# A change to a kernel

A Trainium2 kernel in raw Bass. Each change is traced through the code before it is run; then its result is given, and at the end why.

## The inputs

From the reference program:

~~~python
D_MODEL = 2048
BATCH = 1
SEQ = 256
DEPTH = 1
CHUNK = 64
MIX_WIDTH = D_MODEL
RET_HEADS = 4
RET_DIM = MIX_WIDTH // 2 // RET_HEADS
RET_WIDTH = RET_HEADS * RET_DIM
ATT_Q_HEADS = 16
ATT_KV_HEADS = 2
ATT_GROUP = ATT_Q_HEADS // ATT_KV_HEADS
ATT_DIM = (MIX_WIDTH - RET_WIDTH) // ATT_Q_HEADS
ATT_WIDTH = ATT_Q_HEADS * ATT_DIM
ATT_KV_WIDTH = ATT_KV_HEADS * ATT_DIM
WINDOW = 128
WINDOW_CHUNKS = WINDOW // CHUNK
D_FF = 5632
CONV_WIDTH = 3
RET_ROT_BASE = 10000.0
EPS = 1e-6
IN_WIDTH = 4 * RET_WIDTH + ATT_WIDTH + 2 * ATT_KV_WIDTH
N_MOD = 6
kernel_name = "hybrid_retention_swa_convglu_adaln"
_drawn_inputs = setup_inputs
def setup_inputs(seed: int = 0) -> dict:
    key = jax.random.key(seed)
    ks = jax.random.split(key, 20)
    f32 = jnp.float32
    n = lambda k, shape, s: jax.random.normal(k, shape, f32) * s
    return {
        "x": n(ks[0], (BATCH, SEQ, D_MODEL), 1.0),
        "c": n(ks[1], (BATCH, D_MODEL), 1.0),
        "w_ada": n(ks[2], (DEPTH, D_MODEL, N_MOD * D_MODEL), 0.5 * D_MODEL ** -0.5),
        "b_ada": n(ks[3], (DEPTH, N_MOD * D_MODEL), 0.02),
        "g_mix": 1.0 + n(ks[4], (DEPTH, D_MODEL), 0.05),
        "w_in": n(ks[5], (DEPTH, D_MODEL, IN_WIDTH), D_MODEL ** -0.5),
        "b_in": n(ks[6], (DEPTH, IN_WIDTH), 0.02),
        "sinks": n(ks[7], (DEPTH, ATT_Q_HEADS), 1.0),
        "w_out": n(ks[8], (DEPTH, MIX_WIDTH, D_MODEL), MIX_WIDTH ** -0.5),
        "g_ffn": 1.0 + n(ks[9], (DEPTH, D_MODEL), 0.05),
        "w_up": n(ks[10], (DEPTH, D_MODEL, 2 * D_FF), D_MODEL ** -0.5),
        "w_conv": n(ks[11], (DEPTH, CONV_WIDTH, D_FF), CONV_WIDTH ** -0.5),
        "b_conv": n(ks[12], (DEPTH, D_FF), 0.02),
        "w_down": n(ks[13], (DEPTH, D_FF, D_MODEL), D_FF ** -0.5),
        "w_final_ada": n(ks[14], (D_MODEL, 2 * D_MODEL), 0.5 * D_MODEL ** -0.5),
        "b_final_ada": n(ks[15], (2 * D_MODEL,), 0.02),
        "g_final": 1.0 + n(ks[16], (D_MODEL,), 0.05),
    }
def setup_inputs(seed=0):
    import zlib
    import numpy as np
    out = dict(_drawn_inputs(seed))
    spreads = {}
    factors = {'g_mix': 4.289, 'b_in': 6.597, 'sinks': 8.0, 'g_ffn': 3.695, 'b_conv': 8.0}
    for name, (base, spread) in spreads.items():
        noise = np.random.default_rng([zlib.crc32(name.encode()), seed]).standard_normal(out[name].shape)
        drawn = base * np.exp(spread * noise) if base else spread * noise
        out[name] = __import__('jax').numpy.asarray(drawn.astype(out[name].dtype))
    for name, factor in factors.items():
        out[name] = (out[name] * factor).astype(out[name].dtype)
    return out
~~~

## The kernel

This version passes the check below. Parts that the changes do not touch are left out, as marked.

~~~python
from contextlib import ExitStack
import numpy as np
import concourse.bass as bass
from concourse import mybir
F32 = mybir.dt.float32
F32R = mybir.dt.float32r
ALU = mybir.AluOpType
ACT = mybir.ActivationFunctionType
P = 128
D, S, FF = 2048, 256, 5632
CHUNK = 64
KT = D // P
TT = S // P
RH, RD = 4, 256
AH, AKV, AD = 16, 2, 64
FT = FF // P
EPS = 1e-6
GW = 1024
RING = 4
COL_RQ, COL_RK, COL_RV, COL_RG, COL_AQ, COL_AK = (i * GW for i in range(6))
AKV_W = 2 * AKV * AD
AK_TILES = GW // AKV_W
FRONT = 7
AQ_STEPS = [FRONT * (k // 4) + (0, 1, 3, 4)[k % 4] for k in range(KT)]
RQA_STEPS = [FRONT * (r // 2) + (2, 5)[r % 2] for r in range(KT // 2)]
AK_STEPS = [FRONT * n + 6 for n in range(4)]
STEP_RQB = 4 * FRONT
STEP_RK, STEP_RV, STEP_RG, STEP_WO0, STEP_WO1, STEP_UP = (STEP_RQB + KT // 2 + KT * i for i in range(6))
HEAD_BANK = (5, 6, 7, 4)
UG = FF // (GW // 2)
STEP_DN = STEP_UP + UG * KT
STEPS = STEP_DN + 2 * FT
LOOP = 8
ADA_PAIRS = 4
JOB_SH2, JOB_SC2, JOB_GT1, JOB_GT2, JOB_FSC, JOB_FSH = 4, 6, 8, 10, 12, 14
JOBS = 16
# ... lines 37 to 43 stand in the diff
    with ctx:
        def sb(name, shape, dt=F32):
            return ctx.enter_context(nc.sbuf_tensor(name, shape, dt))
        def sem(name):
            return ctx.enter_context(nc.semaphore(name))
        raw = sb("raw", [P, RING, 2 * GW])
        whi = sb("whi", [P, RING, GW], F32R)
        wlo = sb("wlo", [P, RING, GW], F32R)
# ... lines 52 to 55 left out
        xb = sb("xb", [P, TT, D])
        gate = sb("gate", [P, D])
        arena = sb("arena", [P, 12288])
        ident = sb("ident", [P, P])
# ... lines 60 to 64 left out
        conv_col = sb("conv_col", [P, 2 * FT])
        conv_col2 = sb("conv_col2", [P, 2 * FT + 10])
# ... lines 67 to 69 left out
        ssq = sb("ssq", [P, 16])
        rstd = sb("rstd", [P, 8])
        smx = sb("smx", [P, 6, 16])
        aqT = arena[:, 0:2048].rearrange("p (i s) -> p i s", s=S)
# ... lines 74 to 81 stand in the diff
        qT = arena[:, 6400:8448].rearrange("p (h e s) -> p h e s", e=2, s=S)
        kT = arena[:, 8448:10496].rearrange("p (h e s) -> p h e s", e=2, s=S)
# ... lines 84 to 90 stand in the diff
        v_sb = xb[:, 0, :].rearrange("p (t e) -> p t e", t=TT)
        g_sb = gate[:, :].rearrange("p (t e) -> p t e", t=TT)
        xn1 = raw[:, 2:4, :]
        xn = arena[:, 0:4096].rearrange("p (t n) -> p t n", t=TT)
        actT = arena[:, 0:FT * S]
        glu_tmp = arena[:, FT * S:FT * S + 4 * S].rearrange("p (i s) -> p i s", s=S)
        g_fin = acc[:, 2:4, :].rearrange("p a n -> p (a n)")
        res1_tmp, res2_tmp = (a.rearrange("p i s -> p (i s)") for a in (mod_tmp, glu_tmp[:, 0:2, :]))
        ps = ctx.enter_context(nc.psum_tensor("ps", [P, 8, 512], F32))
# ... lines 100 to 113 left out
        step_done = sem("step_done")
# ... lines 115 to 117 left out
        ada_rows = sem("ada_rows")
# ... lines 119 to 134 left out
        aq_ready = sem("aq_ready")
        k2_ready = sem("k2_ready")
        vt_ps = sem("vt_ps")
        av_ready = sem("av_ready")
        rq_raw = sem("rq_raw")
        rk_raw = sem("rk_raw")
        rot_done = sem("rot_done")
        sc_ps = sem("sc_ps")
        sc_done = sem("sc_done")
# ... lines 144 to 146 left out
        p_norm = sem("p_norm")
        pt_ps = sem("pt_ps")
        pt_done = sem("pt_done")
        pt_used = sem("pt_used")
        att_ready = sem("att_ready")
# ... lines 152 to 219 left out
        def _(sp):
# ... lines 221 to 228 left out
            sp.dma_start(ident[:, :], eye[:, :]).then_inc(rows_in, 16)
# ... lines 230 to 234 left out
            sp.dma_start(rows[0:FT, 2, 0:P], w_conv[0, 2].rearrange("(k p) -> k p", p=P)).then_inc(rows_in, 16)
            sp.dma_start(rows[FT:2 * FT, 2, 0:P], b_conv[0].rearrange("(k p) -> k p", p=P)).then_inc(rows_in, 16)
# ... lines 237 to 240 left out
            def load_step(step, src, k):
                if step % 2 == 0 and step >= 2 * RING:
                    sp.wait_ge(lo_ready, step - 2 * RING + 2)
                sp.dma_start(raw_of(step).rearrange("p (k n) -> p k n", k=k), src).then_inc(raw_in[raw_slot(step)], 16)
# ... lines 245 to 278 left out
            with sp.Fori(0, UG) as g:
                with sp.Fori(0, 2) as half:
                    for i in range(4):
                        sp.wait_ge(lo_ready, g * KT + half * LOOP + (STEP_UP - LOOP + 2 * (i + 1)))
                        slot = raw_slot(STEP_UP + 2 * i)
                        for j in range(2):
                            sp.dma_start(raw[:, slot:slot + 1, j * GW:(j + 1) * GW].rearrange("p a (b n) -> p a b n", b=2),
                                         w_up_k[:, bass.ds(half * LOOP + (2 * i + j), 1), :, bass.ds(g * 512, 512)])\
                                .then_inc(raw_in[slot], 16)
            w_dn_k = w_down[0].rearrange("(k p) n -> p k n", p=P)
            def down_turn(turn, k0, group, slots):
                for n, i in enumerate(slots):
                    sp.wait_ge(lo_ready, turn * LOOP + (STEP_DN - LOOP + 2 * (i + 1)))
                    slot = raw_slot(STEP_DN + 2 * i)
                    sp.dma_start(raw[:, slot, :].rearrange("p (k n) -> p k n", k=2),
                                 w_dn_k[:, bass.ds(k0 + 2 * n, 2), group * GW:(group + 1) * GW])\
                        .then_inc(raw_in[slot], 16)
# ... lines 296 to 310 left out
            sp.wait_ge(stored, 16 * 2 * TT)
        @block.gpsimd
        def _(pool):
# ... lines 314 to 316 left out
            def column(job):
                if job < JOB_SH2:
                    return job * 512
                part = {JOB_SH2: 3 * D, JOB_SC2: 4 * D, JOB_GT1: 2 * D, JOB_GT2: 5 * D, JOB_FSC: D, JOB_FSH: 0}
# ... lines 321 to 338 left out
            def load_unit(job, k, slot):
                col, dst = column(job), ada_of_slot(slot).rearrange("p (a n) -> p a n", a=1)
                if job < JOB_SH2:
                    src = ada_2k[:, bass.ds(k, 1), :, col:col + 512]
                    dst = dst.rearrange("p a (s n) -> p a s n", s=2)
                else:
                    src = (ada_k if job < JOB_FSC else fin_k)[:, bass.ds(k, 1), col:col + GW]
                pool.dma_start(dst, src).then_inc(ada_in[slot], 16)
# ... lines 347 to 355 left out
            def mixed_units():
                for u, (job, k, _) in enumerate(MIXED):
                    if u < RING:
                        pool.wait_ge(ada_pe, PAIRS * JOB_SH2 - RING + u // 2 + 1)
# ... lines 360 to 362 left out
            def slot_free(u):
                job, k, on_pe = MIXED[u]
                if on_pe:
                    pool.wait_ge(ada_pe, PAIRS * JOB_SH2 + k // 2 + 1)
# ... lines 367 to 406 left out
        def _(act):
            def hi(step):
                act.wait_ge(raw_in[raw_slot(step)], raw_value(step))
                if step >= RING:
                    act.wait_ge(step_done, step - RING + 1)
                nc.scalar.activation(whi[:, step % RING, :], raw_of(step), ACT.Copy).then_inc(hi_ready, 1)
            def hi_turn(i, step0, steps):
                if i % 2 == 0:
                    act.wait_ge(raw_in[raw_slot(step0 + i)], steps * (4 if step0 < STEP_DN else 2) + raw_value(step0 + i))
                act.wait_ge(step_done, steps + (step0 + i - RING + 1))
                nc.scalar.activation(whi[:, i % RING, :], raw_of(step0 + i),
                                     ACT.Copy).then_inc(hi_ready, 1)
# ... lines 419 to 421 left out
            def modulate(k, kind, src, tmp_base, h_base):
                if k >= 2:
                    act.wait_ge(hlo_ready, h_base + k - 1)
                nc.scalar.activation(mod_tmp[:, k % 2, :], src, ACT.Identity, scale=mod_col[:, kind, k:k + 1],
                                     bias=mod_col[:, kind + 1, k:k + 1]).then_inc(tmp_ready, 1)
                act.wait_ge(tmp_ready, tmp_base + k + 1)
                nc.scalar.activation(hhi[:, k, :], mod_tmp[:, k % 2, :], ACT.Copy).then_inc(hhi_ready, 1)
# ... lines 429 to 436 left out
            nc.scalar.activation(c_pad[:, :, 0], c_act[:, :], ACT.Copy).then_inc(cact_ready, 1)
            act.wait_ge(x_in, 32)
            sink = arena[:, 6400:8448]
            for t in range(TT):
# ... lines 441 to 443 left out
            root(1, TT)
            for b in range(0, 8, 2):
                act.wait_ge(xt_ps, b + 1)
                nc.scalar.activation(xT[:, 2 * b:2 * b + 2, :].rearrange("p k s -> p (k s)"), ps[:, x_bank(b), :],
                                     ACT.Copy).then_inc(xt_even, 1)
# ... lines 449 to 453 left out
                for k in range(4 * job, 4 * job + 4):
                    modulate(k, 0, xT[:, k, :], 0, 0)
                hi_group(FRONT * job, 3, FRONT + 3 if job < 3 else FRONT)
# ... lines 457 to 464 stand in the diff
                    for e in range(2):
# ... lines 466 to 478 stand in the diff
                for i in range(8 * part, 8 * part + 8):
                    pt = (p0, p1)[i % 2][:, i // 2, :]
                    nc.scalar.activation(pt, pt, ACT.Exp, bias=smx[:, 2, i:i + 1], scale=AD ** -0.5,
                                         accum_out=smx[:, 3, i:i + 1]).then_inc(exp_done, 1)
                if part:
                    nc.scalar.activation(smx[:, 4, :], smx[:, 4, :], ACT.Exp).then_inc(esink, 1)
            def normalise(batch, part):
                act.wait_ge(den_ready, batch + 1)
                for i in range(4 * part, 4 * part + 4):
                    pt = (p0, p1)[i % 2][:, i // 2, :]
                    nc.scalar.activation(pt, pt, ACT.Copy, scale=smx[:, 5, i:i + 1]).then_inc(p_norm, 1)
            def att_tile(n):
                act.wait_ge(pt_used, 2 * n + 2)
                nc.scalar.activation(aqT[:, n, :], ps[:, 2 + (n % 2 if n >= 4 else 0), 0:S], ACT.Copy).then_inc(att_ready, 1)
# ... lines 493 to 501 stand in the diff
                    i = 2 * h + t
                    if i >= 2:
                        act.wait_ge(o_ssq, i - 1)
                    nc.scalar.activation(mod_tmp[:, t, :], ps[:, 4 + h, t * RD:(t + 1) * RD], ACT.Square,
                                         accum_out=ssq[:, i:i + 1]).then_inc(o_ssq, 1)
            def mix_hi(b):
                act.wait_ge(mixt_ps, b + 1)
                nc.scalar.activation(hhi[:, 2 * b:2 * b + 2, :].rearrange("p k s -> p (k s)"), ps[:, 4 + b, :],
                                     ACT.Copy).then_inc(hhi_ready, 1)
            for p in range(STEP_WO0 - STEP_RQB):
                hi(STEP_RQB + p)
# ... lines 513 to 542 stand in the diff
                if 51 <= p < 55:
                    i = p - 51
                    act.wait_ge(att_ready, 2 * i + 2)
                    nc.scalar.activation(hhi[:, 8 + 2 * i:10 + 2 * i, :], aqT[:, 2 * i:2 * i + 2, :], ACT.Copy)\
                        .then_inc(hhi_ready, 1)
            for i in range(KT):
# ... lines 549 to 551 left out
                elif i == 4:
                    for t in range(TT):
# ... lines 554 to 556 left out
                elif i in (8, 9):
# ... lines 558 to 561 left out
            def gate_out(n, blocks, bank0):
                for i, b in enumerate(blocks):
                    act.wait_ge(gt_ps, n + i + 1)
                    nc.scalar.activation(gate[:, b * 512:(b + 1) * 512], ps[:, bank0 + i, :], ACT.Copy).then_inc(gt_ready, 1)
            def squares(n, part, done, sink):
                act.wait_ge(part, n + 1)
# ... lines 568 to 572 left out
            sink = arena[:, 4352:4864]
            for i in range(KT):
# ... lines 575 to 577 left out
                elif i in (6, 8, 10, 12):
# ... lines 579 to 586 left out
            for b in range(4):
                cb = slice(b * 512, (b + 1) * 512)
                nc.scalar.activation(xn[:, 1, cb], xb[:, 1, cb], ACT.Copy, scale=rstd[:, 1:2]).then_inc(xn2_act, 1)
# ... lines 590 to 594 left out
            def glu_linear(slot, tile, src):
                nc.scalar.activation(slot, src, ACT.Identity, scale=conv_col2[:, bass.ds(tile, 1)],
                                     bias=conv_col2[:, bass.ds(tile + FT, 1)]).then_inc(glu_lin, 1)
            def glu_act(slot, tile):
                act.wait_ge(glu_conv, tile * 2 + 2)
                nc.scalar.activation(slot, slot, ACT.Silu).then_inc(glu_silu, 1)
# ... lines 601 to 611 left out
            def down_turn(turn, tile0, tile_of=None):
                for i in range(LOOP):
                    hi_turn(i, STEP_DN, turn * LOOP)
                    tile = tile0 + i if tile_of is None else tile_of(i)
                    nc.scalar.activation(hhi[:, i, :], actT[:, bass.ds(tile * S, S)], ACT.Copy).then_inc(hhi_ready, 1)
            act.wait_ge(glu_done, FT - 4 + 1)
            down_turn(0, 0)
            act.wait_ge(step_done, STEP_DN)
# ... lines 620 to 628 left out
            act.wait_ge(glu_done, FT + 1)
# ... lines 630 to 634 left out
            with act.Fori(7, 11) as turn:
                down_turn(turn, turn * LOOP - FT)
            for n in range(4, 8):
                squares(n, x2_part, x2_ssq, sink)
            root(4, TT)
        @block.vector
        def _(dve):
# ... lines 642 to 646 left out
            def lo(step):
                dve.wait_ge(hi_ready, step + 1)
                nc.vector.tensor_tensor(wlo[:, step % RING, :], raw_of(step), whi[:, step % RING, :],
                                        ALU.subtract).then_inc(lo_ready, 1)
            def lo_turn(i, step0, steps):
                dve.wait_ge(hi_ready, steps + (step0 + i + 1))
                nc.vector.tensor_tensor(wlo[:, i % RING, :], raw_of(step0 + i),
                                        whi[:, i % RING, :], ALU.subtract).then_inc(lo_ready, 1)
            def ada_row(a, w, c_col):
                nc.vector.scalar_tensor_tensor(a, w, c_col, a, ALU.mult, ALU.add).then_inc(ada_acc, 1)
# ... lines 657 to 660 left out
                if rows_before(job) + k:
                    dve.wait_ge(ada_acc, rows_before(job) + k)
                ada_row(acc[:, acc_of(job), :], ada_of_slot(ada_slot(job, k)), c_act[:, k:k + 1])
            def pe_rows(job):
# ... lines 665 to 671 stand in the diff
                dve.wait_ge(ada_in[i], job * 64 + turn * 16 + ada_value(JOB_GT2, 0) - 64 * JOB_GT2)
                dve.wait_ge(ada_acc, rows_before(job) + turn * RING + i)
                ada_row(acc[:, bass.ds(buf, 1), :], ada_raw[:, i:i + 1, :], c_act[:, bass.ds(turn * RING + i, 1)])
            def mod_cols(job, bank, col0):
                dve.wait_ge(ada_red, job + 1)
                parts = mod_parts(job)
                for n, (kind, k, count, cols) in enumerate(parts):
                    src = ps[:, bank, col0:col0 + 8][:, cols]
                    dst = mod_col[:, kind, k:k + count]
                    if kind % 2:
                        ins = nc.vector.tensor_copy(dst, src)
                    else:
                        ins = nc.vector.scalar_tensor_tensor(dst, src, 1.0, g_col[:, kind // 2, k:k + count],
                                                             ALU.add, ALU.mult)
# ... lines 686 to 693 left out
            def rstd_of(dst, src, n):
                link(nc.vector.tensor_scalar(dst, src, 1.0 / n, EPS, ALU.mult, ALU.add))
# ... lines 696 to 699 left out
            for t in range(TT):
# ... lines 701 to 707 left out
            for dst, col, count in ((g_col[:, :, :].rearrange("p i k -> p (i k)"), 0, 2 * KT), (conv_col[:, :], 32, 2 * FT),
# ... lines 709 to 725 left out
            def values_out():
                dve.wait_ge(const_in, 16 * 2)
                dve.wait_ge(vt_ps, 1)
                nc.vector.tensor_copy(av.rearrange("p t d -> p (t d)"), ps[:, 2, 0:2 * P]).then_inc(av_ready, 1)
            def rotate(dst, raw_done, n, i):
                ev, od = dst[:, :, 0, :], dst[:, :, 1, :]
                cos, sin = (cs[:, j:j + 1, :].broadcast_to([P, RH, S]) for j in range(2))
                if i == 0:
                    dve.wait_ge(raw_done, 2 * RH)
                    dve.wait_ge(late_in, 16 * 2)
                    if n:
                        dve.wait_ge(rot_done, n)
                    ins = nc.vector.tensor_tensor(rot_tmp[:, 0], od, sin, ALU.mult)
                elif i == 1:
                    ins = nc.vector.tensor_tensor(rot_tmp[:, 1], ev, sin, ALU.mult)
                elif i == 2:
                    dve.wait_ge(rot_done, n + 2)
                    ins = nc.vector.tensor_tensor(ev, ev, cos, ALU.mult)
                elif i == 3:
                    ins = nc.vector.tensor_tensor(od, od, cos, ALU.mult)
                elif i == 4:
                    dve.wait_ge(rot_done, n + 3)
                    ins = nc.vector.tensor_tensor(ev, ev, rot_tmp[:, 0], ALU.subtract)
                else:
                    dve.wait_ge(rot_done, n + 4)
                    ins = nc.vector.tensor_tensor(od, od, rot_tmp[:, 1], ALU.add)
                ins.then_inc(rot_done, 1)
            def scores_out(batch, i):
                t, n = i % 2, 16 * batch + i
                dve.wait_ge(sc_ps, n - t + 2)
                pt, mk = ((p0, mask[:, 0:P]), (p1, mask[:, P:P + S]))[t]
                nc.vector.tensor_tensor_reduce(pt[:, i // 2, :], ps[:, i // 2 % 3, t * S:t * S + (1 + t) * P], mk, 1.0, -3e38,
                                               ALU.add, ALU.max, smx[:, 0, i:i + 1]).then_inc(sc_done, 1)
            def maxima(batch):
                dve.wait_ge(sc_done, 16 * batch + 16)
                sk = sink_b[:, 8 * batch:8 * batch + 8].rearrange("p (h a) -> p h a", a=1).broadcast_to([P, 8, 2])
                def pair(r):
                    return smx[:, r, :].rearrange("p (h a) -> p h a", a=2)
                link(nc.vector.scalar_tensor_tensor(pair(1), pair(0), AD ** -0.5, sk, ALU.mult, ALU.max))
                nc.vector.tensor_scalar(smx[:, 2, :], smx[:, 1, :], -1.0, None, ALU.mult).then_inc(nm_ready, 1)
                nc.vector.tensor_tensor(pair(4), sk, pair(1), ALU.subtract).then_inc(nm_ready, 1)
            def denominators(batch):
                dve.wait_ge(exp_done, 16 * batch + 16)
                dve.wait_ge(esink, batch + 1)
                link(nc.vector.tensor_tensor(smx[:, 5, :], smx[:, 3, :], smx[:, 4, :], ALU.add))
                nc.vector.reciprocal(smx[:, 5, :], smx[:, 5, :]).then_inc(den_ready, 1)
            def att_lo(i):
# ... lines 773 to 817 stand in the diff
                elif p in (47, 49, 51, 53):
                    h = (p - 47) // 2
                    dve.wait_ge(dec_in, 16)
                    dve.wait_ge(st_ps, h + 1)
# ... lines 822 to 827 left out
            for i in range(KT):
                lo(STEP_WO0 + i)
                if i == 2:
                    dve.wait_ge(step_done, STEP_WO0)
                    for n in range(4):
                        t, b = n // 2, n % 2
                        nc.vector.tensor_tensor(g_sb[:, t, b * 512:(b + 1) * 512], ps[:, n, :],
                                                gate[:, GW + b * 512:GW + (b + 1) * 512], ALU.add).then_inc(g_raw, 1)
                elif i == 3:
                    dve.wait_ge(o_ssq, 8)
                    rstd_of(rstd[:, 0:8], ssq[:, 0:8], RD)
                elif i in (5, 6):
# ... lines 840 to 846 left out
                elif i in (9, 10):
# ... lines 848 to 852 left out
                for _ in range(units_at(STEP_WO0 - STEP_RQB + i)):
                    unit(units)
                    units += 1
            def residual(n, bank0, part, gt_base, res_tmp):
# ... lines 857 to 860 left out
                nc.vector.tensor_tensor(xs, xs, res_tmp, ALU.add).then_inc(part, 1)
                dve.wait_ge(part, n + 1)
# ... lines 863 to 872 left out
            for n in range(4, 8):
                dve.wait_ge(*((out_ps, n - 3) if n < 7 else (step_done, STEP_UP)))
                residual(n, 4, x1_part, 0, res1_tmp)
            def total_rstd(done):
                dve.wait_ge(done, 8)
                s = ssq[:, 8:16].rearrange("p (g t b) -> p t g b", g=2, t=2)
                half = ssq[:, 0:4].rearrange("p (t b) -> p t b", t=2)
# ... lines 880 to 896 left out
            def taps(tile, bank_tiles, slot, bank):
                dve.wait_ge(glu_lin, bank_tiles)
                for d in (1, 2):
                    if d == 2:
                        dve.wait_ge(glu_conv, tile * 2 + 1)
                    nc.vector.scalar_tensor_tensor(slot(d), bank(d), conv_col[:, bass.ds(tile + (2 - d) * FT, 1)], slot(d),
                                                   ALU.mult, ALU.add).then_inc(glu_conv, 1)
# ... lines 904 to 906 left out
            def up_pair(pair, with_ada):
                with dve.Fori(0, 2) as q:
                    with dve.Fori(0, 2) as half:
# ... lines 910 to 918 left out
                        for m in range(2):
                            glu_product(pair * 8 + q * 4 + half * 2 + m, glu_tmp[:, bass.ds(half * 2 + m, 1), :],
                                        ps[:, bass.ds(half - q * 4 + 6, 1), m * S:(m + 1) * S]).then_inc(glu_done, 1)
# ... lines 922 to 951 left out
            dve.wait_ge(step_done, STEP_DN + FT)
# ... lines 953 to 958 left out
            for b in range(4):
                dve.wait_ge(fsc_ps, b + 1)
                g = g_fin[:, b * 512:(b + 1) * 512]
                nc.vector.scalar_tensor_tensor(g, ps[:, b, :], 1.0, g, ALU.add, ALU.mult).then_inc(fin_scale, 1)
# ... lines 963 to 968 left out
            for n in range(4, 8):
                dve.wait_ge(*((out_ps, n) if n < 7 else (step_done, STEPS)))
# ... lines 971 to 975 left out
            for t in range(TT):
                for q in range(2):
# ... lines 978 to 980 left out
                    if q == 0:
                        nc.vector.scalar_tensor_tensor(blocks, blocks, rstd[:, t:t + 1], ps[:, 0:2, :],
                                                       ALU.mult, ALU.add).then_inc(y_ready, 1)
                    else:
                        link(nc.vector.scalar_tensor_tensor(xs, xs, rstd[:, t:t + 1], g_fin[:, GW:D], ALU.mult, ALU.mult))
                        nc.vector.tensor_tensor(blocks, blocks, ps[:, 2:4, :], ALU.add).then_inc(y_ready, 1)
        @block.tensor
        def _(pe):
            def passes(out_ap, lhs, rhs, start, skip):
                nc.tensor.matmul(out_ap, lhs[0], rhs[0], start=start, stop=False, skip_group_check=skip)
                nc.tensor.matmul(out_ap, lhs[0], rhs[1], start=False, stop=False, skip_group_check=skip)
                return nc.tensor.matmul(out_ap, lhs[1], rhs[0], start=False, stop=True, skip_group_check=skip)
            def columns(slot, k, start, bank_of, cols=None, order=range(4), free=None):
                for b in order:
                    if free and free[b]:
                        pe.wait_ge(*free[b])
                    for m in (2 * b, 2 * b + 1):
                        c0 = cols(m) if cols else slice(m * P, (m + 1) * P)
                        last = passes(bank_of(b)[:, (m % 2) * S:(m % 2 + 1) * S],
                                      (whi[:, slot, c0], wlo[:, slot, c0]), (hhi[:, k, :], hlo[:, k, :]),
                                      start and m % 2 == 0, True)
                last.then_inc(step_done, 1)
            def tokens(slot, k, start, bank0, order=range(4), free=None, final=False):
                for n in order:
# ... lines 1005 to 1008 left out
                    last = passes(ps[:, bank0 + n, :], (hhi[:, k, ts], hlo[:, k, ts]),
                                  (whi[:, slot, cb], wlo[:, slot, cb]), start, True)
                    if final and n < 3:
                        last.then_inc(out_ps, 1)
                last.then_inc(step_done, 1)
            def sum_columns(job, bank, col0):
                if job <= JOB_SH2:
                    pe.wait_ge(ada_rows, job + 1)
                else:
                    pe.wait_ge(ada_acc, rows_before(job + 1))
                for i in range(4 if job <= JOB_SH2 else 0):
                    last = nc.tensor.matmul(ps[:, bank, col0 + 2 * i:col0 + 2 * i + 2],
                                            acc[:, acc_of(job), i * P:(i + 1) * P], pick[:, :], start=True, stop=True)
                for i in range(0 if job <= JOB_SH2 else 8):
                    last = nc.tensor.matmul(ps[:, bank, col0 + i:col0 + i + 1], acc[:, acc_of(job), i * P:(i + 1) * P],
                                            ones[:, 0:1], start=True, stop=True)
                last.then_inc(ada_red, 1)
            def sum_rows(job, bank0, done):
                pe.wait_ge(ada_acc, rows_before(job + 1))
                for b in range(2):
                    nc.tensor.matmul(ps[:, bank0 + b, :], ones[:, :], acc[:, acc_of(job), b * 512:(b + 1) * 512],
                                     start=True, stop=True).then_inc(done, 1)
# ... lines 1031 to 1040 stand in the diff
                    pe.wait_ge(ada_in[slot], ada_value(job, k))
                    for b in range(2):
                        row = 32 * (2 * j + b)
                        last = nc.tensor.matmul(ps[row:row + 32, bank, :], c_pad[:, k, :],
                                                ada_of_slot(slot)[:, b * 512:(b + 1) * 512],
                                                start=n == 0, stop=True, skip_group_check=True)
                last.then_inc(ada_pe, 1)
# ... lines 1048 to 1051 left out
            pe.wait_ge(xn_ready, TT)
            for k in range(KT):
                if k == 14:
                    pe.wait_ge(xt_even, 1)
                for t in range(TT):
                    c0 = (k % 2) * S + t * P
                    last = nc.tensor.transpose(ps[:, x_bank(k // 2), c0:c0 + P], xn1[:, t, k * P:(k + 1) * P], ident[:, :])
                if k % 2:
                    last.then_inc(xt_ps, 1)
            pe.wait_ge(xt_even, 4)
            pe.wait_ge(xt_odd, 4)
            for col, n, src in ((0, 2 * KT, rows[0:2 * KT, 0, 0:P]), (32, 2 * FT, rows[0:2 * FT, 1, 0:P]),
                                (128, 2 * FT + 10, rows[0:2 * FT + 10, 2, 0:P]), (256, 8, rows[0:8, 3, 0:RD:2]),
                                (264, 8, rows[0:8, 3, 1:RD:2])):
                nc.tensor.transpose(ps[:, 4, col:col + n], src, ident[0:n, 0:n]).then_inc(cols_ps, 1)
            def keys_values(n):
                pe.wait_ge(lo_ready, AK_STEPS[n] + 1)
                slot = AK_STEPS[n] % RING
                for i in range(AK_TILES):
# ... lines 1071 to 1077 stand in the diff
                ada_pair(0, n)
            pe.wait_ge(ones_ready, 6)
            def split_dims(m):
                return slice((m // 2) * RD + m % 2, (m // 2 + 1) * RD, 2)
            def two_heads(step, k0, heads, free=None):
                pe.wait_ge(lo_ready, step + 1)
                slot = step % RING
                for h in heads:
                    if free and h == heads[-1]:
                        pe.wait_ge(*free)
                    for kk in range(2):
                        for e in range(2):
                            first = kk * (GW // 2) + (h - heads[0]) * RD
                            c = slice(first + e, first + RD, 2)
                            last = passes(ps[:, HEAD_BANK[h], e * S:(e + 1) * S], (whi[:, slot, c], wlo[:, slot, c]),
                                          (hhi[:, k0 + kk, :], hlo[:, k0 + kk, :]), k0 + kk + e == 0, True)
                last.then_inc(step_done, 1)
# ... lines 1095 to 1101 stand in the diff
                if job:
                    keys_values(job - 1)
                k = 4 * job
# ... lines 1105 to 1110 left out
                two_heads(RQA_STEPS[2 * job], k, (0, 1))
# ... lines 1112 to 1120 left out
                two_heads(RQA_STEPS[2 * job + 1], k + 2, (0, 1))
            keys_values(3)
            def att_scores(batch, i):
                n, h, t = 16 * batch + i, i // 2, i % 2
                if i >= 6 and t == 0:
                    pe.wait_ge(sc_done, n - 4)
                half = slice(AD * (h % 2), AD * (h % 2 + 1))
                nc.tensor.matmul(ps[:, i // 2 % 3, t * S:t * S + (1 + t) * P], aqT[half, 4 * batch + h // 2, t * P:(t + 1) * P],
                                 k2[half, batch, 0:(1 + t) * P], start=True, stop=True).then_inc(sc_ps, 1)
            def att_values(batch, h):
                n = 8 * batch + h
# ... lines 1132 to 1156 stand in the diff
                    for e in range(2):
                        last = nc.tensor.matmul(o, kT[:, h, e, m * P:(m + 1) * P], qT[:, h, e, cols],
                                                start=m == 0 and e == 0, stop=e == 1, skip_group_check=True)
                last.then_inc(st_ps, 1)
            def ret_values(h):
                pe.wait_ge(st_ready, h + 1)
                v0, v1 = (v_sb[:, t, h * RD:(h + 1) * RD] for t in range(TT))
# ... lines 1164 to 1168 left out
            freed = {STEP_RK: [(rq_raw, 2 * h + 2) for h in range(RH)],
                     STEP_RV: [(rk_raw, 2 * HEAD_BANK.index(4 + n) + 2) for n in range(4)],
                     STEP_RG: [(mod_ready, 6), (pt_done, 16), (att_ready, 7), (att_ready, 8)]}
            pe.wait_ge(mod_ready, 4)
            for p in range(STEP_WO0 - STEP_RQB):
# ... lines 1174 to 1180 stand in the diff
                        columns(step % RING, k, k == 0, lambda b: ps[:, HEAD_BANK[b], :], split_dims, order, freed.get(step))
                    elif step < STEP_RG:
                        tokens(step % RING, k, k == 0, 4, order, freed.get(step))
                    else:
# ... lines 1185 to 1214 stand in the diff
                elif p in (44, 46, 48, 50):
                    if p == 44:
                        pe.wait_ge(rot_done, 12)
                        pe.wait_ge(v_ready, 4)
                    ret_scores((p - 44) // 2)
                elif p in (49, 51, 53, 55):
                    ret_values((p - 49) // 2)
            for i in range(KT):
# ... lines 1223 to 1226 left out
                if i in (5, 6):
                    for b in (2 * (i - 5), 2 * (i - 5) + 1):
                        pe.wait_ge(mix_ready, 2 * b + 2)
                        for j in range(4):
                            k, t = 2 * b + j // 2, j % 2
                            last = nc.tensor.transpose(ps[:, 4 + b, j * P:(j + 1) * P], g_sb[:, t, k * P:(k + 1) * P],
                                                       ident[:, :])
                        last.then_inc(mixt_ps, 1)
# ... lines 1235 to 1244 left out
            def x_tiles(k0):
# ... lines 1246 to 1250 left out
                for k in (k0, k0 + 1):
                    for t in range(TT):
                        c0 = (k % 2) * S + t * P
                        last = nc.tensor.transpose(ps[:, (k // 2) % 4, c0:c0 + P], xn[:, t, k * P:(k + 1) * P], ident[:, :])
                    last.then_inc(xn2_ps, 1)
# ... lines 1256 to 1276 left out
            pe.wait_ge(glu_done, FT - 4 + 1)
            down_turn(0, 0, lambda i: 0)
            down_turn(1, None, lambda i: 0)
            pe.wait_ge(glu_done, FT + 1)
# ... lines 1281 to 1328 left out
~~~

## The check

Each version is built for the chip and then run in the instruction-level simulator with its race detector on. The run must end, and the outputs must be finite and agree with the reference within bounds. A version can fail by a data race, a semaphore race, a deadlock, NaN or inf, wrong values, a read of memory that it has not written, or a refusal by the build. The simulator fills memory that was never written with NaN and refuses most reads of bytes that still belong to an earlier tile.

## Change 1, to the kernel above

~~~diff
--- before.py
+++ after.py
@@ -37,7 +37,8 @@
 JOB_DVE = JOB_SH2 + 1
 MIXED = [(JOB_DVE + n // KT, n % KT, False) if i < 4 else (JOB_SH2, 2 * g + i - 4, True)
          for g in range(KT // 2) for i, n in enumerate([4 * g, 4 * g + 1, 4 * g + 2, 4 * g + 3, 0, 0])]
-PAIR_AT = [4 * n + 1 for n in range(KT // 2)]
+PAIR_AT = (2, 4, 7, 11, 15, 19, 23, 27)
+AQ_BANK, AK_BANK, ADA_BANK = (0, 1, 2, 4), 3, 3
 def build(nc, x, c, w_ada, b_ada, g_mix, w_in, b_in, sinks, w_out, g_ffn, w_up, w_conv, b_conv,
           w_down, w_final_ada, b_final_ada, g_final, rot, decay, masks, eye, out):
     ctx = ExitStack()
@@ -74,8 +75,8 @@
         k2 = arena[:, 2048:2560].rearrange("p (i s) -> p i s", s=S)
         av = arena[:, 2560:2816].rearrange("p (t d) -> p t d", d=P)
         cs = arena[:, 2816:3328].rearrange("p (i s) -> p i s", s=S)
-        p0 = arena[:, 3328:4352].rearrange("p (h k) -> p h k", k=P)
-        p1 = arena[:, 4352:6400].rearrange("p (h k) -> p h k", k=S)
+        probs = arena[:, 3328:6400].rearrange("p (h k) -> p h k", k=P + S)
+        p0, p1 = probs[:, :, 0:P], probs[:, :, P:P + S]
         dec = arena[:, 3328:4864].rearrange("p (h k) -> p h k", k=384)
         sT = arena[:, 4864:6400].rearrange("p (h k) -> p h k", k=384)
         rows = arena[:, 3328:3328 + 4 * 256].rearrange("p (i n) -> p i n", n=256)
@@ -84,7 +85,7 @@
         ada_more = [arena[:, c:c + GW] for c in (0, GW, 4352, 4352 + GW)]
         xT = arena[:, 6400:10496].rearrange("p (k s) -> p k s", s=S)
         mask = arena[:, 10496:10880]
-        pT = arena[:, 10880:11520].rearrange("p (i k) -> p i k", k=320)
+        pT = probs[:, :, 0:320]
         avT = arena[:, 11520:11520 + S]
         mod_tmp = arena[:, 11520:12032].rearrange("p (i s) -> p i s", s=S)
         rot_tmp = xb[:, 0, :].rearrange("p (i h s) -> p i h s", i=2, s=S)
@@ -457,8 +458,8 @@
             def queries():
                 act.wait_ge(step_done, AQ_STEPS[-1] + 1)
                 for i in range(8):
-                    nc.scalar.activation(aqT[:, i, :], ps[:, i // 2, (i % 2) * S:(i % 2 + 1) * S], ACT.Identity,
-                                         bias=conv_col2[:, 2 * FT + i:2 * FT + i + 1]).then_inc(aq_ready, 1)
+                    nc.scalar.activation(aqT[:, i, :], ps[:, AQ_BANK[i // 2], (i % 2) * S:(i % 2 + 1) * S],
+                                         ACT.Identity, bias=conv_col2[:, 2 * FT + i:2 * FT + i + 1]).then_inc(aq_ready, 1)
             def retention_in(step_end, dst, which, done, heads=range(RH)):
                 act.wait_ge(step_done, step_end)
                 for h in heads:
@@ -466,13 +467,13 @@
                         nc.scalar.activation(dst[:, h, e, :], ps[:, HEAD_BANK[h], e * S:(e + 1) * S], ACT.Identity,
                                              bias=rqk_col[:, e, 4 * which + h:4 * which + h + 1]).then_inc(done, 1)
             def key_heads():
-                act.wait_ge(step_done, STEP_RQB)
+                act.wait_ge(step_done, AK_STEPS[-1] + 1)
                 for head in range(AKV):
                     src = slice(AD * head, AD * (head + 1))
                     for half in range(2):
-                        nc.scalar.activation(k2[AD * half:AD * (half + 1), head, :], ps[src, 4, 0:S], ACT.Identity,
+                        nc.scalar.activation(k2[AD * half:AD * (half + 1), head, :], ps[src, AK_BANK, 0:S], ACT.Identity,
                                              bias=conv_col2[src, 2 * FT + 8:2 * FT + 9]).then_inc(k2_ready, 1)
-                nc.scalar.activation(avT, ps[:, 4, S:2 * S], ACT.Identity,
+                nc.scalar.activation(avT, ps[:, AK_BANK, S:2 * S], ACT.Identity,
                                      bias=conv_col2[:, 2 * FT + 9:2 * FT + 10]).then_inc(k2_ready, 1)
             def exps(batch, part):
                 act.wait_ge(nm_ready, 2 * batch + 2)
@@ -493,9 +494,7 @@
             def probs_out(batch, h):
                 n = 8 * batch + h
                 act.wait_ge(pt_ps, n + 1)
-                if n >= 2:
-                    act.wait_ge(pt_used, n - 1)
-                nc.scalar.activation(pT[:, h % 2, :], ps[:, h % 2, 0:320], ACT.Copy).then_inc(pt_done, 1)
+                nc.scalar.activation(pT[:, h, :], ps[:, h % 2, 0:320], ACT.Copy).then_inc(pt_done, 1)
             def head_squares(h):
                 act.wait_ge(o_ps, h + 1)
                 for t in range(TT):
@@ -513,30 +512,31 @@
                 if p == 1:
                     queries()
                 elif p == 2:
+                    retention_in(RQA_STEPS[-1] + 1, qT, 0, rq_raw, range(2))
+                elif p == 3:
                     key_heads()
-                elif p == 3:
-                    retention_in(RQA_STEPS[-1] + 1, qT, 0, rq_raw, range(2))
                 elif p == 10:
                     retention_in(STEP_RK, qT, 0, rq_raw, range(2, RH))
                 elif p in (11, 12):
                     exps(0, p - 11)
+                elif 14 <= p < 18:
+                    normalise(0, p - 14)
                 elif p == 26:
                     retention_in(STEP_RV, kT, 1, rk_raw)
-                elif p in (32, 33):
-                    exps(1, p - 32)
-                elif 13 <= p < 17:
-                    normalise(0, p - 13)
-                elif 34 <= p < 38:
-                    normalise(1, p - 34)
+                elif p in (30, 31):
+                    exps(1, p - 30)
+                elif 33 <= p < 37:
+                    normalise(1, p - 33)
                 elif p == 41:
                     act.dma_start(dec, decay[:, :, :]).then_inc(dec_in, 16)
                 if 16 <= p < 24:
                     probs_out(0, p - 16)
-                    if p % 2:
-                        att_tile((p - 17) // 2)
+                if p in (19, 21, 23, 25):
+                    att_tile((p - 19) // 2)
+                if 35 <= p < 39:
+                    probs_out(1, 2 * (p - 35))
+                    probs_out(1, 2 * (p - 35) + 1)
                 if 37 <= p < 41:
-                    probs_out(1, 2 * (p - 37))
-                    probs_out(1, 2 * (p - 37) + 1)
                     att_tile(4 + p - 37)
                 if p in (52, 54):
                     head_squares((p - 52) // 2)
@@ -665,7 +665,7 @@
                 dve.wait_ge(bias_in, bias_value(job))
                 dve.wait_ge(ada_pe, PAIRS * (job + 1))
                 a = acc[:, acc_of(job), 0:512]
-                nc.vector.tensor_tensor(a, ps[:, 7 if job < JOB_SH2 else 3, :], a, ALU.add).then_inc(ada_rows, 1)
+                nc.vector.tensor_tensor(a, ps[:, 7 if job < JOB_SH2 else ADA_BANK, :], a, ALU.add).then_inc(ada_rows, 1)
             def ada_turn(job, buf, turn, i):
                 if i == 0:
                     dve.wait_ge(bias_in, bias_value(job))
@@ -773,45 +773,43 @@
                 dve.wait_ge(hhi_ready, H_ATT + i + 1)
                 nc.vector.tensor_tensor(hlo[:, 8 + 2 * i:10 + 2 * i, :], aqT[:, 2 * i:2 * i + 2, :],
                                         hhi[:, 8 + 2 * i:10 + 2 * i, :], ALU.subtract).then_inc(hlo_ready, 1)
-            none_at = (7, 11, 24, 26, 30, 32, 33, 42, 45, 52, 57, 59, 63, 65, 68, 70, 71)
-            two_at = (0, 17, 25, 34, 35, 37)
+            none_at = (3, 4, 5, 6, 42, 43, 44, 57, 58, 61, 62, 68, 70, 71)
+            two_at = (48,)
             units = 3
             def units_at(p):
                 return 0 if p in none_at else 2 if p in two_at else 1
             for p in range(STEP_WO0 - STEP_RQB):
                 lo(STEP_RQB + p)
-                if p == 4:
+                if p == 12:
                     values_out()
-                if p == PAIR_AT[-1] + 3:
+                if p == PAIR_AT[-1] + 4:
                     pe_rows(JOB_SH2)
-                if 5 <= p < 11:
-                    for i in range(3 * (p - 5), min(3 * (p - 4), 16)):
+                if 6 <= p < 10:
+                    for i in range(4 * (p - 6), 4 * (p - 5)):
                         scores_out(0, i)
-                    if p == 10:
+                    if p == 9:
                         maxima(0)
                 elif p == 13:
                     denominators(0)
-                elif 17 <= p < 23:
-                    rotate(qT, rq_raw, 0, p - 17)
-                elif 25 <= p < 31:
-                    for i in range(3 * (p - 25), min(3 * (p - 24), 16)):
+                elif 14 <= p < 20:
+                    rotate(qT, rq_raw, 0, p - 14)
+                elif 26 <= p < 30:
+                    for i in range(4 * (p - 26), 4 * (p - 25)):
                         scores_out(1, i)
-                    if p == 30:
+                    if p == 29:
                         maxima(1)
-                elif p in (31, 32, 33):
-                    rotate(kT, rk_raw, 6, p - 31)
-                elif p == 34:
+                elif p == 32:
                     denominators(1)
-                elif p in (38, 39, 40):
-                    rotate(kT, rk_raw, 6, p - 35)
-                elif p == 41:
+                elif 33 <= p < 39:
+                    rotate(kT, rk_raw, 6, p - 33)
+                elif p == 42:
                     dve.wait_ge(ada_red, JOB_DVE + 1)
                     mod_cols(JOB_SH2, 0, 0)
                     mod_cols(JOB_DVE, 0, 8)
-                elif p in (42, 43):
+                elif p in (43, 44):
                     dve.wait_ge(rot_done, 12)
                     dve.wait_ge(step_done, STEP_RG)
-                    t = p - 42
+                    t = p - 43
                     for b in range(2):
                         nc.vector.tensor_tensor(v_sb[:, t, b * 512:(b + 1) * 512], ps[:, 4 + 2 * t + b, :],
                                                 gate[:, b * 512:(b + 1) * 512], ALU.add).then_inc(v_ready, 1)
@@ -1031,10 +1029,10 @@
             def ada_pair(job, n):
                 if n == 0:
                     if job == JOB_SH2:
-                        pe.wait_ge(aq_ready, 8)
+                        pe.wait_ge(k2_ready, 5)
                     elif job:
                         pe.wait_ge(mod_ready, job)
-                bank = 7 if job < JOB_SH2 else 3
+                bank = 7 if job < JOB_SH2 else ADA_BANK
                 for j in range(2):
                     k = 2 * n + j
                     slot = ada_slot(job, k)
@@ -1071,7 +1069,7 @@
                     k, c0 = AK_TILES * n + i, i * AKV_W
                     for part in range(2):
                         c = slice(c0 + part * P, c0 + (part + 1) * P)
-                        last = passes(ps[:, 4, part * S:(part + 1) * S], (whi[:, slot, c], wlo[:, slot, c]),
+                        last = passes(ps[:, AK_BANK, part * S:(part + 1) * S], (whi[:, slot, c], wlo[:, slot, c]),
                                       (hhi[:, k, :], hlo[:, k, :]), k == 0 and part == 0, True)
                 last.then_inc(step_done, 1)
             for n in range(4, 8):
@@ -1095,7 +1093,7 @@
             def att_queries(k):
                 pe.wait_ge(hlo_ready, k + 1)
                 pe.wait_ge(lo_ready, AQ_STEPS[k] + 1)
-                columns(AQ_STEPS[k] % RING, k, k == 0, lambda b: ps[:, b, :])
+                columns(AQ_STEPS[k] % RING, k, k == 0, lambda b: ps[:, AQ_BANK[b], :])
             pe.wait_ge(cols_ready, 4)
             for job in range(4):
                 sum_columns(job, 7, 8 * job)
@@ -1132,25 +1130,24 @@
                 pe.wait_ge(pt_done, n + 1)
                 if h % 2 == 0 and h >= 2 + 2 * batch:
                     pe.wait_ge(att_ready, n // 2 - batch)
+                elif batch and h == 2:
+                    pe.wait_ge(ada_rows, JOB_SH2 + 1)
                 o = ps[AD * (h % 2):AD * (h % 2 + 1), 2 + batch * (h // 2 % 2), :]
                 v0, v1 = (av[:, t, AD * batch:AD * (batch + 1)] for t in range(TT))
-                pr = pT[:, h % 2, :]
+                pr = pT[:, h, :]
                 nc.tensor.matmul(o[:, 0:P], v0, pr[:, 0:P], start=True, stop=True, skip_group_check=True)
                 nc.tensor.matmul(o[:, P:2 * P], v1, pr[:, 192:320], start=False, stop=False, skip_group_check=True)
                 last = nc.tensor.matmul(o[:, P:P + 64], v0, pr[:, P:192], start=False, stop=True, skip_group_check=True)
                 last.then_inc(pt_used, 1)
-            def att_head(batch, h):
+            def att_probs(batch, h):
                 n = 8 * batch + h
-                if h < 8:
-                    pe.wait_ge(p_norm, 16 * batch + 2 * h + 2)
-                    if h >= 2:
-                        pe.wait_ge(pt_done, n - 1)
-                    bank = ps[:, h % 2, :]
-                    nc.tensor.transpose(bank[:, 0:P], p0[:, h, :], ident[:, :])
-                    nc.tensor.transpose(bank[:, P:192], p1[0:64, h, 0:P], ident[0:64, 0:64])
-                    nc.tensor.transpose(bank[:, 192:320], p1[:, h, P:2 * P], ident[:, :]).then_inc(pt_ps, 1)
-                if h:
-                    att_values(batch, h - 1)
+                pe.wait_ge(p_norm, 16 * batch + 2 * h + 2)
+                if h >= 2:
+                    pe.wait_ge(pt_done, n - 1)
+                bank = ps[:, h % 2, :]
+                nc.tensor.transpose(bank[:, 0:P], p0[:, h, :], ident[:, :])
+                nc.tensor.transpose(bank[:, P:192], p1[0:64, h, 0:P], ident[0:64, 0:64])
+                nc.tensor.transpose(bank[:, 192:320], p1[:, h, P:2 * P], ident[:, :]).then_inc(pt_ps, 1)
             def ret_scores(h):
                 for m, cols in ((0, slice(0, S)), (1, slice(P, S))):
                     o = ps[:, 4 + h, m * S:m * S + cols.stop - cols.start]
@@ -1174,7 +1171,7 @@
                 step, k = STEP_RQB + p, (p - KT // 2) % KT
                 order = (1, 2, 3, 0) if step in (STEP_RV, STEP_RG) else range(4)
                 if step < STEP_RK:
-                    two_heads(step, 2 * p, (2, 3), None if p else (k2_ready, 5))
+                    two_heads(step, 2 * p, (2, 3), None if p else (aq_ready, 8))
                 else:
                     pe.wait_ge(lo_ready, step + 1)
                     if step < STEP_RV:
@@ -1185,30 +1182,36 @@
                         tokens(step % RING, (8 + k) % KT, k == 0, 0, order, freed.get(step))
                 if p in PAIR_AT:
                     ada_pair(JOB_SH2, PAIR_AT.index(p))
-                if 1 <= p < 8:
-                    if p == 1:
+                if 2 <= p < 6:
+                    if p == 2:
                         pe.wait_ge(aq_ready, 8)
-                        for t in range(TT):
-                            last = nc.tensor.transpose(ps[:, 2, t * P:(t + 1) * P], avT[:, t * P:(t + 1) * P], ident[:, :])
-                        last.then_inc(vt_ps, 1)
-                    if p == 2:
+                        pe.wait_ge(k2_ready, 5)
+                    for i in range(4 * (p - 2), 4 * (p - 1)):
+                        att_scores(0, i)
+                elif p == 8:
+                    pe.wait_ge(sc_done, 16)
+                    for t in range(TT):
+                        last = nc.tensor.transpose(ps[:, 2, t * P:(t + 1) * P], avT[:, t * P:(t + 1) * P], ident[:, :])
+                    last.then_inc(vt_ps, 1)
+                elif 22 <= p < 26:
+                    if p == 22:
+                        pe.wait_ge(pt_done, 8)
+                        pe.wait_ge(att_ready, 4)
+                    for i in range(4 * (p - 22), 4 * (p - 21)):
+                        att_scores(1, i)
+                if 12 <= p < 20:
+                    att_probs(0, p - 12)
+                if 14 <= p < 22:
+                    if p == 14:
                         pe.wait_ge(av_ready, 1)
-                    for i in range(3 * (p - 2), min(3 * (p - 1), 16)):
-                        if p > 1:
-                            att_scores(0, i)
-                elif 13 <= p < 22:
-                    att_head(0, p - 13)
-                elif 22 <= p < 28:
-                    if p == 22:
-                        pe.wait_ge(att_ready, 4)
-                    for i in range(3 * (p - 22), min(3 * (p - 21), 16)):
-                        att_scores(1, i)
-                elif 34 <= p < 39:
-                    if p == 34:
-                        pe.wait_ge(ada_rows, JOB_SH2 + 1)
-                    for h in range(2 * (p - 34), min(2 * (p - 33), 9)):
-                        att_head(1, h)
-                elif p == 39:
+                    att_values(0, p - 14)
+                if 31 <= p < 35:
+                    att_probs(1, 2 * (p - 31))
+                    att_probs(1, 2 * (p - 31) + 1)
+                if 33 <= p < 37:
+                    att_values(1, 2 * (p - 33))
+                    att_values(1, 2 * (p - 33) + 1)
+                if p == 38:
                     pe.wait_ge(pt_done, 15)
                     sum_columns(JOB_SH2, 0, 0)
                     sum_columns(JOB_DVE, 0, 8)
~~~

### Trace

1. The hunks, in order.
- `PAIR_AT` changes from 1,5,…,29 to (2,4,7,11,15,19,23,27). Queries move to PSUM banks 0,1,2,4, keys/values to bank 3, and the ada bank stays 3.
- `p0`/`p1` become slices of one `probs` block (arena 3328:6400). `pT` aliases `probs[:, :, 0:320]`, one slot per head.
- ACT: `queries`, `key_heads` and `probs_out` change banks, waits and slots. The `p` schedule moves.
- DVE: `pe_rows` bank name, `none_at`, `two_at` and the `p` schedule change.
- PE: `ada_pair` waits `k2_ready` 5. `keys_values` and `att_queries` change banks. `att_head` is split into `att_probs` and `att_values`, and the `p` schedule moves.

2. Bank 4. `att_queries` writes it from job 0, after `pe.wait_ge(cols_ready, 4)`. Five transposes read out of bank 4 are copied by a partly hidden list, so whether four copies cover all five cannot be read. Columns 256:272 are adjacent and could be one copy. Head 3 of RQB uses bank 4 (`HEAD_BANK[3]`), and `two_heads` waits `(aq_ready, 8)` before it. ACT gives that at p=1, after `hi(STEP_RQB+1)`, which needs only step_done STEP_RQB-2. Closed, apart from the hidden copy list.

3. Bank 3. `key_heads` runs at ACT p=3; hi(RQB+3) needs step_done RQB. PE first uses the bank again in pair 0 at p=2, behind `k2_ready` 5. Batch 1 heads 2 and 3 use bank 3 after `ada_rows` 5. `AK_STEPS[-1]+1` = 28 = STEP_RQB, so the key wait is unchanged.

4. Can batch 0 scores deadlock? PE p=2..5 issues four each. At p=3, i=6 waits sc_done 2, which DVE gives at p=6. hi(6) needs RQB+3, and step 3 is already done (RQB+4). At p=4, i=10 waits 6 (DVE p=7, needs RQB+4). At p=5, i=14 waits 10 (DVE p=8). At p=8 the avT transpose waits sc_done 16 (DVE p=9), and bank 2 is then free. `values_out` at DVE p=12 feeds `av_ready` for PE p=14. Closed.

5. Batch 0 probabilities. PE p=12 waits p_norm 2 (ACT p=14, with den_ready from DVE p=13); hi(14) needs RQB+11. PE p=14, h=2, waits pt_done 1 (ACT p=16, needs RQB+13, has RQB+15). PE p=16 `att_values(0,2)` waits att_ready 1 (ACT p=19, needs RQB+16, has RQB+17). PE p=20 waits att_ready 3 (ACT p=23, needs RQB+20, has RQB+21). PE p=22 waits att_ready 4 (ACT p=25, needs RQB+22, has RQB+23). Closed.

6. Batch 1. PE p=23, i=6, waits sc_done 18 (DVE p=26, needs RQB+23, has RQB+24). PE p=32 waits pt_done 9 (ACT p=35, needs RQB+32, has RQB+33). PE p=34 waits pt_done 13 (ACT p=37, has RQB+35, needs RQB+34). `att_values(1,4)` waits att_ready 5 (ACT p=37), and `att_values(1,6)` waits 6 (ACT p=38). PE p=40 waits `mod_ready` 6, made at DVE p=42; hi(42) needs RQB+39 and has RQB+40. Closed.

7. Does `pT` over `probs` race? `probs_out(h)` waits `pt_ps` n+1, counted on the last of head h's three transposes, and heads occupy separate 384-column rows. Batch 1 `scores_out` overwrites pT after `sc_ps`; PE issued those scores after waiting pt_done 8 and att_ready 4, and att_ready 4 needs pt_used 8. The `dec` DMA at ACT p=41 overlaps heads 0..3, and `att_tile(7)` before it waited pt_used 16. `sT` (heads 4..7) is written after `st_ps`, later on PE. The Trainium skill's PSUM page says matmuls start and complete in program order, which carries these. Closed.

8. Ada ring against the new pairs. Unit d of DVE is u=6*(d//4)+d%4, and pair n is u=6n+4, 6n+5. Pair n needs d=4n+1 done if each slot is reused after four units. DVE starts at d=3: p=0,1,2 do 3,4,5, p=3..6 do none, and p=7 does 6. Pair 1 (PE p=4) needs d5, done at p=2. Pair 2 (PE p=7) needs d9 at DVE p=10; hi(10) needs RQB+7, has RQB+8. Pair 3 (p=11) needs d13 at DVE p=14; needs RQB+11, has RQB+12. Pair 7 (p=27) needs d29 at p=30, needs RQB+27, has RQB+28; DVE p=27..29 needs scores of PE p≤25. The reverse need, d=4n+6 behind pair n, falls at DVE p=4n+7, no earlier than the pair. Closed.

9. Do the unit counts still add up? `units_at(p)` runs for p=0..55 and, in the WO0 loop, for `STEP_WO0 - STEP_RQB + i` = 56..71, assuming the left-out tail of the first loop calls it at every p. STEP_WO0-STEP_RQB = 8+48 = 56, so there are 72 positions.
- Before: 17 in `none_at`, 6 in `two_at`: 72-17+6 = 61, plus `units = 3` gives 64 = 4*KT, exactly four whole jobs (5..8).
- After: `none_at` holds 3,4,5,6,42,43,44,57,58,61,62,68,70,71, which is 14, and `two_at` holds one: 72-14+1 = 59, giving 62.

The loops call only `unit(units)` and `units += 1`; no cap or catch-up is printed in the WO0 loop. Job 8 (`JOB_GT1`) is thus two rows short when WO0 ends.

10. What follows from 62? `sum_rows(8, …)` waits `ada_acc >= rows_before(9)`. The unit code waits `ada_acc >= rows_before(job)+k`, and `ada_turn` for later jobs waits `rows_before(job) + turn * RING + i`. If the left-out WO1 loop numbers its units from 4*KT, unit 64 waits for a count two above what was made, on the very queue that would make it. If it continues with `units` at one per step, it ends at 78 rather than 80, and the first `ada_turn` of `JOB_GT2` waits two above, again on its own increments. Either way DVE stops for ever and the rest stops behind it. Only a loop that runs until a fixed total would repair it. Lines 863 to 872 are left out, so this cannot be excluded. The old sum landing exactly on 64 suggests that the tuples themselves carry the total.

11. Acc reuse: new d48 (first of job 8) comes near p=51, after the mod columns at p=42, so the order is no worse there. The mapping `acc_of` is left out.

12. Weighing. Bank moves, the pT alias and the attention schedule close under steps 2 to 8. The one open disagreement is the total of 62 units against 64; it gives a deadlock on every schedule unless a hidden catch-up exists. The forecast is a hang in the ada accumulation on DVE, with PE, ACT and the loads waiting behind it.

Verdict before the run: it deadlocks (chance of passing: 35 in 100).

### Result

The version deadlocked.

~~~text
DeadlockException: Deadlock detected!
simulate(): machine quiescent with 45 timeline(s) still parked — deadlock:
  core 0 I-2139: parked on SemWait { wait: SyncWait { sync_type: semaphore, id: 172, ant_name: Some("gt_ps"), wait_mode: sem_ge_imm, wait_value: Some(3), wait_reg: None }, receive_overhead_ns: 8 }
  core 0 I-3686: parked on SemWait { wait: SyncWait { sync_type: semaphore, id: 122, ant_name: Some("hi_ready"), wait_mode: sem_ge_imm, wait_value: Some(117), wait_reg: None }, receive_overhead_ns: 7 }
  core 0 I-7918: parked on SemWait { wait: SyncWait { sync_type: semaphore, id: 126, ant_name: Some("ada_acc"), wait_mode: sem_ge_imm, wait_value: Some(80), wait_reg: None }, receive_overhead_ns: 29 }
[cut]
~~~

## Trying a fix

Steps 9 and 10 found the two missing units. DVE, parked at `hi_ready` 117, has finished WO1 and left `ada_acc` at 78. `ada_acc` 80 is `rows_before(9 + 1)`, likely PE's `sum_rows` for job 9, not `ada_turn`. ACT's `gt_ps` 3 hangs on it. The tuples need two more.

~~~diff
--- before.py
+++ after.py
@@ -775,5 +775,5 @@
                                         hhi[:, 8 + 2 * i:10 + 2 * i, :], ALU.subtract).then_inc(hlo_ready, 1)
             none_at = (3, 4, 5, 6, 42, 43, 44, 57, 58, 61, 62, 68, 70, 71)
-            two_at = (48,)
+            two_at = (48, 50, 52)
             units = 3
             def units_at(p):
~~~

Positions 50 and 52 gain one unit each: 3 + 72 - 14 + 3 = 64, so WO1 should end at 80. The running total is 52 after p=52 and 55 after p=55, as in the passing kernel, and from p=41 on never exceeds it, so accumulator reuse comes no earlier. Both positions miss the DVE retention work at 47, 49, 51 and 53. The main risk is a fault past the stop that the deadlock hid. Chance of passing: 82 in 100.

The patched version passed the check.

The run confirms that two more units at printed positions are enough and that the deadlock hid no second fault; the patched version was not run on a chip. The patch cures the fault: the two rows are now made and no order is added. Positions 50 and 52 now carry two units each. That `ada_acc` stood at 78 rests on left-out WO1 lines. Any two positions where units can safely be added could serve.

## Why change 1 failed

The rule is the code's own count: the units placed by `none_at`, `two_at` and the starting `units = 3` have to fill four whole jobs of `KT` rows, because consumers wait for whole jobs through `rows_before`. Before change 1, 17 zeros against 6 doubles gave exactly that total. These are real semaphore waits, so a chip would hang too.

The trace in hindsight. The forecast of a deadlock was right; the engine it named as the first to stop was not. Step 9 decided it; its recount holds.

Step 10 is false in "Either way DVE stops for ever and the rest stops behind it": PE stops first, then ACT, and DVE only at the first `lo` of the up stage. Its branch ending "at 78 rather than 80" fits, but the stop is not the first `ada_turn` of `JOB_GT2`. Step 12 repeats this with "a hang in the ada accumulation on DVE, with PE, ACT and the loads waiting behind it".

The result settles the doubt over a hidden catch-up: none makes up the two rows. Steps 9 and 10 leaned on left-out loops, step 2 on the hidden copy list, step 11 on `acc_of`. The patched version keeps the bank moves, the `pT` alias and the attention schedule of steps 2 to 7 unchanged, and passes.

To carry over. When a change rewrites a table that spreads a fixed amount of work over steps, sum the old and the new table over every position where it is called, and compare the totals with the semaphore values that consumers wait for.
